# A change to a kernel

A Trainium2 kernel in raw Bass. Each change is traced through the code before it is run; then its result is given, and at the end why.

## The inputs

From the reference program:

~~~python
D_MODEL = 1024
BATCH = 1
SEQ = 512
DEPTH = 2
DEC_BATCH = 1
DEC_SEQ = 32
PAST_LEN = 256
CHUNK = 64
Q_BLOCK = 128
N_MEM = 256
MEM_HEADS = 4
MEM_HEAD = D_MODEL // MEM_HEADS
MEM_SCALE = MEM_HEAD ** -0.5
RG_WIDTH = D_MODEL // 4
RG_BLOCKS = 4
RG_BLOCK = RG_WIDTH // RG_BLOCKS
CONV_W = 4
LRU_C = 8.0
RW_HEADS = 4
RW_HEAD = 64
RW_WIDTH = RW_HEADS * RW_HEAD
RW_DECAY_LORA = 32
RW_A_LORA = 32
RW_G_LORA = 64
RW_IN = 3 * RW_WIDTH + RW_DECAY_LORA + RW_A_LORA + RW_G_LORA
RW_SPLITS = [RW_WIDTH, 2 * RW_WIDTH, 3 * RW_WIDTH, 3 * RW_WIDTH + RW_DECAY_LORA,
             3 * RW_WIDTH + RW_DECAY_LORA + RW_A_LORA]
GN_EPS = 64e-5
L2_EPS = 1e-12
MLA_HEADS = 8
QK_NOPE = 64
QK_ROPE = 32
V_HEAD = 64
Q_LORA = 256
KV_LORA = 128
MLA_IN = Q_LORA + KV_LORA + QK_ROPE
MLA_WIDTH = MLA_HEADS * V_HEAD
MLA_SCALE = (QK_NOPE + QK_ROPE) ** -0.5
ROPE_BASE = 10000.0
MIX_IN = 2 * RG_WIDTH + RW_IN + MLA_IN
MIX_SPLITS = [RG_WIDTH, 2 * RG_WIDTH, 2 * RG_WIDTH + RW_IN]
EPS = 1e-6
~~~

The reference program's inputs, by name, type and shape:

~~~text
x_prompt: float32 [1, 512, 1024]
x_sample: float32 [1, 32, 1024]
state_rg_conv: float32 [2, 1, 3, 256]
state_rg_h: float32 [2, 1, 256]
state_rw_shift: float32 [2, 1, 896]
state_rw_wkv: float32 [2, 1, 4, 64, 64]
cache_mla_ckv: float32 [2, 1, 256, 128]
cache_mla_krope: float32 [2, 1, 256, 32]
cache_mem_k: float32 [2, 1, 256, 4, 256]
cache_mem_v: float32 [2, 1, 256, 4, 256]
mem_prompt: float32 [1, 256, 1024]
norm_mix: float32 [2, 1024]
w_in: float32 [2, 1024, 1824]
rg_conv_w: float32 [2, 4, 256]
rg_conv_b: float32 [2, 256]
rg_wa: float32 [2, 4, 64, 64]
rg_ba: float32 [2, 256]
rg_wx: float32 [2, 4, 64, 64]
rg_bx: float32 [2, 256]
rg_lambda: float32 [2, 256]
rw_mu: float32 [2, 896]
rw_w0: float32 [2, 256]
rw_w2: float32 [2, 32, 256]
rw_a0: float32 [2, 256]
rw_a2: float32 [2, 32, 256]
rw_g2: float32 [2, 64, 256]
rw_k_k: float32 [2, 256]
rw_k_a: float32 [2, 256]
rw_r_k: float32 [2, 4, 64]
rw_gn_w: float32 [2, 256]
rw_gn_b: float32 [2, 256]
mla_q_norm: float32 [2, 256]
mla_kv_norm: float32 [2, 128]
mla_w_uq: float32 [2, 256, 8, 96]
mla_w_uk: float32 [2, 128, 8, 64]
mla_w_uv: float32 [2, 128, 8, 64]
w_out: float32 [2, 1024, 1024]
norm_mem: float32 [2, 1024]
norm_mem_kv: float32 [2, 1024]
mem_w_q: float32 [2, 1024, 4, 256]
mem_w_k: float32 [2, 1024, 4, 256]
mem_w_v: float32 [2, 1024, 4, 256]
mem_w_o: float32 [2, 4, 256, 1024]
norm_ffn: float32 [2, 1024]
ffn_w1: float32 [2, 1024, 4096]
ffn_w2: float32 [2, 4096, 1024]
norm_final: float32 [1024]
~~~

## The kernel

This version passes the check below. Parts that the changes do not touch are left out, as marked.

~~~python
import numpy as np
import concourse.bass as bass
from concourse import mybir
from contextlib import ExitStack
DEPTH, SEQ, DEC, PAST, D = 2, 512, 32, 256, 1024
T = SEQ + DEC
HALF = T // 2
KT = D // 128
MEM, MHEADS = 256, 4
RG_COLS, CONV = 2, 4
RGW = (CONV - 1) + SEQ + (CONV - 1) + DEC
XCW = RGW - (CONV - 1)
# ... lines 13 to 15 left out
CH = 64
# ... lines 17 to 20 left out
HEADS, NOPE, ROPE = 8, 64, 32
# ... lines 22 to 24 left out
KEYS = T + PAST
# ... lines 26 to 43 left out
for _name, _w in (("wa", 256), ("wx", 256), ("low", 256), ("uq", 2 * HEADS * 128),
                  ("uk", HEADS * NOPE), ("uv", HEADS * 64), ("ckv", PAST), ("kr", PAST), ("S0", 128)):
# ... lines 46 to 50 left out
for _name, _w in (("ident", 128), ("ones", 128), ("bones", 128), ("mask2", 256), ("lev", 7 * CH),
                  ("id64", CH), ("cos", T), ("sin", T), ("reset", FR), ("maskk", SEQ), ("g_final", 8)):
# ... lines 53 to 55 left out
IN = ["x6", "g0", "g1", "x2", "x3", "x0", "x1", "gate0", "gate1", "cq0", "cq1", "ckv", "x4", "x5", "kr"]
# ... lines 57 to 71 left out
def evac_value(layer, tile):
    eng = EVAC_ENGINE[STREAM[tile][0]]
    return eng, layer * EVAC_PER_LAYER[eng] + sum(
        EVAC_ENGINE[t[0]] == eng and t in EVACUATED for t in STREAM[:tile + 1])
OUTS = [("y_out", (128, 8, T)), ("last_out", (DEPTH, 128, 30)), ("wkv_out", (DEPTH, 128, 2, 2, 64)),
# ... lines 77 to 88 stand in the diff
    MEM_STEPS += [("score", _u), ("turn", _u - 1) if _u else ("", 0),
                  ("weigh", 4 * (_h - 1) + _b) if _h and _b < 4 else ("", 0)] + [("", 0)] * (_b == 4)
MEM_STEPS += [("turn", len(MUNITS) - 1)] + [("weigh", 4 * MHEADS - 4 + _i) for _i in range(4)]
DIVIDES = {_i + 2: _n for _i, (_kind, _n) in enumerate(MEM_STEPS) if _kind == "score"}
def chunks_of(g):
    return (0, 1) if g < NG - 1 else (0,)
LANES = [list(range(0, NG - 1, 2)), [NG - 1] + list(range(1, NG - 1, 2))]
def lane_of(g):
    return int(g in LANES[1])
def _rec_steps():
    lanes = []
    for groups in LANES:
        lane = []
        for g in groups:
            lane += [("tokens", g, 0), ("score_l", g, 0), ("score_m", g, 0), ("merge", g, 0)]
            for b in range(1, LEVELS):
                lane += [("cross", g, b), ("merge", g, b)]
            lane += [("solve", g, 0), ("blocks", g, 0)] + [("state", g, c) for c in chunks_of(g)]
        lanes.append(lane)
    alone = len(lanes[1]) - len(lanes[0]) - 3
    lanes[1], first = lanes[1][alone:], lanes[1][:alone]
    slots = [("factor", 0, i) for i in range(FACTOR_STEPS)] + first
    for pair in zip(*lanes):
        slots += pair
    return slots + lanes[1][-3:], FACTOR_STEPS + alone
# ... lines 114 to 120 stand in the diff
    for i in range(len(REC_STEPS)):
        order += "r"
        if i < FACTOR_STEPS:
            order += ("", "aaa", "aaa", "a", "a")[i]
        elif i < ALONE:
# ... lines 126 to 130 left out
    return order + "a" * (ATT_STEPS - order.count("a"))
TURNS = _turns()
PER_LAYER = {
# ... lines 134 to 139 left out
    "decay_cum": 1, "decay_exp": 1, "factors": 1,
    "tok_T": NG, "tok_out": NG, "score_l": NG, "score_l_out": NG, "score_m": NG, "score_m_out": NG,
    "cross": (LEVELS - 1) * NG, "cross_out": (LEVELS - 1) * NG, "merge": LEVELS * NG, "merge_out": LEVELS * NG,
    "mv": NG, "mv_out": NG, "solve": NG, "solve_out": NG, "blocks": NG, "blocks_out": NG,
# ... lines 144 to 151 stand in the diff
}
def build(nc, wall, lw_d, vec_d, cst_d, x_d, mem_d, mks_d, mvs_d, outs):
    F32, F32R = mybir.dt.float32, mybir.dt.float32r
    ALU = mybir.AluOpType
# ... lines 156 to 158 left out
    with ctx:
# ... lines 160 to 166 left out
        def carve(at, limit, **shapes):
            got = []
            for name, shape in shapes.items():
                col[name] = at
                got.append(place(name, at, (128,) + shape, F32)[(slice(None),) * (len(shape) + 1)])
# ... lines 172 to 176 left out
        xT, hT, ring, lw, vec, derv, cst, rs, stat, last_rows, mrs = carve(
            0, ARENA, xT=(8, T), hT=(8, T), ring=(RING, 8, 128), lw=(NLW,), vec=(DEPTH, NV), derv=(DEPTH, 12),
            cst=(NCST,), rs=(T,), stat=(64,), last_rows=(30,), mrs=(MEM,))
        FIX = col["end"]
        hL = place("hL", col["hT"], [128, 8, T], F32R)
# ... lines 182 to 185 left out
        xs, kk, cq, ckv, kr, rg, gate, raw, ell, bneg, aq, ak, aP, aPT = carve(
# ... lines 187 to 199 left out
        S, = carve(col["end"], MIX, S=(3, 2, CH))
# ... lines 201 to 204 left out
        LG, MG, XX, P, TK, BK = ([a, b] for a, b in zip(ctx0, ctx1))
# ... lines 206 to 216 left out
        PS = ctx.enter_context(nc.psum_tensor("PS", [128, 8 * 512], F32))
        def C(name, a, b, rows=slice(0, 128)):
            return cst[rows, CST[name] + a:CST[name] + b]
        def V(l, name, i=0):
            return vec[:, l, VEC[name] + i:VEC[name] + i + 1]
        def W(name, a, b, rows=slice(0, 128)):
            return lw[rows, LW[name] + a:LW[name] + b]
        def bc(ap, n):
            return ap.unsqueeze(1).to_broadcast([ap.shape[0], n, ap.shape[-1]])
        def plain(ap):
            return ap.bitcast(F32)
        def pair(ap, n=2):
            return ap.rearrange("p (a b) -> p a b", a=n)
        ident, ones, bones = (C(n, 0, 128) for n in ("ident", "ones", "bones"))
        rows_of = [slice(0, 64), slice(64, 128)]
        rope, swap, chunk_rows = slice(64, 96), slice(96, 128), slice(QKD, MKD)
# ... lines 233 to 237 left out
        def bank(i, a=0, b=512):
            return PS[:, i * 512 + a:i * 512 + b]
# ... lines 240 to 253 left out
        before = dict(sq_ready=8, sq_added=7, rms_sum=1, rms_rstd=1)
        def at(l, name, i=1):
            return before.get(name, 0) + l * PER_LAYER[name] + i
        def tile_no(l, st, i=0):
            return l * NT + TILE[(st, i)]
        def wait_tile(e, l, st, i):
            e.wait_ge(pe_done, tile_no(l, st, i) + 1)
        def wait_evac(e, l, st, i):
# ... lines 262 to 290 stand in the diff
            mine = [step for step in REC_STEPS if step[0] == kind]
# ... lines 292 to 297 stand in the diff
            left = list(programs)
            while left:
                left = [p for p in left if next(p, "end") != "end"]
        def values_bank(l, i):
            return 6 if i // 2 % 2 else 2 * (tile_no(l, "mv") % 2)
# ... lines 303 to 306 left out
        def _(e):
# ... lines 308 to 320 left out
            for k in range(8):
                e.wait_ge(y_ready, k + 1)
                e.dma_start(outs["y_out"][:, k, :], hT[:, k, :]).then_inc(stored["y"], 16)
            e.wait_ge(stored["y"], 16 * 8)
        @block.gpsimd
        def _(e):
# ... lines 327 to 336 left out
            for l in range(DEPTH):
# ... lines 338 to 345 left out
                e.tensor_copy(pair(last_rows[:, 26:30]), rh[:, :, SEQ - 1:T:DEC]).then_inc(s["rows_kept"], 1)
                for c, a in ((0, SEQ), (3, RGW - 3)):
                    e.tensor_copy(pair(last_rows[:, 14:26])[:, :, c:c + 3], rg[:, :, a:a + 3])
                wait_evac(e, l, "in", IN.index("x5"))
# ... lines 350 to 359 left out
                e.wait_ge(s["state_out"], at(l, "state_out", nth("state", NG - 1)))
# ... lines 361 to 387 left out
        def _(e):
            def mm(out, a, b, start=True, stop=True):
                return e.matmul(out, lhsT=a, rhs=b, start=start, stop=stop)
# ... lines 391 to 401 left out
            def beside_in(l, i):
                if i == 0:
                    rms(3 * l)
                elif i in (2, 3):
# ... lines 406 to 412 left out
                    rows = slice(32 * m, 32 * m + 32)
# ... lines 414 to 444 left out
            def dense_steps(l, st, group=None, h_from=0):
                for i in range(*((0, {"in": N_IN}.get(st, 8)) if group is None else (8 * group, 8 * group + 8))):
# ... lines 447 to 482 left out
                    if (st, i) == ("out", 1) and l == 0:
                        e.wait_ge(msq_added, 7)
                        mm(bank(6, 0, MEM), ones, msq[:, 0, :]).then_inc(mem_sum, 1)
# ... lines 486 to 490 left out
            for l in range(DEPTH):
                dense(l, "in", h_from=0)
                def part(out, a, b, start=True):
                    return e.matmul(out, lhsT=a, rhs=b, start=start, stop=True, skip_group_check=True)
                def tokens(g):
                    x, n = lane_of(g), 64 * len(chunks_of(g))
                    cols = slice(GRP * g, GRP * g + n)
                    e.wait_ge(s["factors"], at(l, "factors"))
                    i = LANES[x].index(g)
                    if i:
                        p = LANES[x][i - 1]
                        e.wait_ge(s["y_out"], at(l, "y_out", nth("state", p, chunks_of(p)[-1])))
                    for t in range(2):
                        e.transpose(bank(2 * x, 128 * t, 128 * t + 128)[0:n, :], xs[:, 4 + t, cols], ident)
                        e.transpose(bank(2 * x, 256 + 128 * t, 384 + 128 * t)[0:n, :], afr[:, 0, t, cols], ident)
                        e.transpose(bank(2 * x + 1, 128 * t, 128 * t + 128)[0:n, :], be[:, t, cols], ident)
                        last = e.transpose(bank(2 * x + 1, 256 + 128 * t, 384 + 128 * t)[0:n, :], ke[:, t, cols],
                                           ident)
                    last.then_inc(s["tok_T"], 1)
                def quads(g):
                    return [(h, c) for h, c in ((0, 0), (1, 1), (0, 1), (1, 0)) if c in chunks_of(g)]
                def score_l(g):
                    x = lane_of(g)
                    e.wait_ge(s["tok_out"], at(l, "tok_out", nth("tokens", g)))
                    for t in range(2):
                        for h, c in quads(g):
                            f = frames(g, c)
                            part(bank(2 * x + h, 128 * t, 128 * t + 128)[rows_of[c], :], bf[rows_of[h], t, f],
                                 afr[rows_of[h], :, t, f])
# ... lines 520 to 526 stand in the diff
                    x = lane_of(g)
                    e.wait_ge(s["score_l_out"], at(l, "score_l_out", nth("score_l", g)))
                    for t in range(2):
                        for h, c in quads(g):
                            f = frames(g, c)
                            last = part(bank(2 * x + h, 128 * t, 128 * t + 128)[rows_of[c], :], kf[rows_of[h], t, f],
                                        afr[rows_of[h], :, t, f])
                    last.then_inc(s["score_m"], 1)
# ... lines 535 to 564 stand in the diff
                            for h in range(2):
                                for c in chunks_of(g):
                                    r, v = rows_of[c], 2 * t + h
                                    last = part(bank(2 * x + 1, 256 + 64 * v, 320 + 64 * v)[r, :],
                                                MG[x][r, 2 * h + t, 0:64], TK[x][r, 0, 64 * v:64 * v + 64])
                        last.then_inc(s["mv"], 1)
                def solve(g):
                    x = lane_of(g)
                    e.wait_ge(s["merge_out"], at(l, "merge_out", nth("merge", g, LEVELS - 1)))
                    e.wait_ge(s["mv_out"], at(l, "mv_out", nth("solve", g)))
                    for t in range(2):
                        for h in range(2):
                            for c in chunks_of(g):
                                r, v = rows_of[c], 2 * t + h
                                last = part(bank(2 * x, 128 * v, 128 * v + 128)[r, :], XX[x][r, 1, 2 * h + t, :],
                                            TK[x][r, 1:3, 64 * v:64 * v + 64])
                    last.then_inc(s["solve"], 1)
                def blocks(g):
                    x = lane_of(g)
                    e.wait_ge(s["solve_out"], at(l, "solve_out", nth("solve", g)))
                    WY = TK[x][:, 1:3, :].rearrange("p a (b n) -> p (a b) n", b=2)
                    for t in range(2):
                        for i, (h, c) in enumerate(quads(g)):
                            r, v, w = rows_of[c], 2 * t + h, 2 * h + t
                            o = bank(2 * x + c)[rows_of[h], :]
                            tok = [m[r, 64 * v:64 * v + 64] for m in (TK[x][:, 0, :], BK[x][:, 0, :], BK[x][:, 1, :])]
                            V, B, Ke = tok
                            part(o[:, 128 + 64 * t:192 + 64 * t], Ke, V, t == 0)
                            part(o[:, 64 * t:64 * t + 64], WY[r, v, 0:64], B, False)
                            part(o[:, 256 + 64 * t:320 + 64 * t], WY[r, v, 0:64], LG[x][r, w, 64:128], False)
                            part(o[:, 384 + 64 * t:448 + 64 * t], V, MG[x][r, w, 64:128], False)
                        for h, c in quads(g):
                            r, v, w = rows_of[c], 2 * t + h, 2 * h + t
                            o = bank(2 * x + c)[rows_of[h], :]
                            part(o[:, 128 + 64 * t:192 + 64 * t], BK[x][r, 0, 64 * v:64 * v + 64], WY[r, v, 64:128],
                                 False)
                            last = part(o[:, 384 + 64 * t:448 + 64 * t], WY[r, v, 64:128], LG[x][r, w, 64:128], False)
                    last.then_inc(s["blocks"], 1)
                def state(g, c):
                    x, n = lane_of(g), 2 * g + c
                    e.wait_ge(s["blocks_out"], at(l, "blocks_out", nth("blocks", g)))
                    if 0 < n < NCH - 1:
                        e.wait_ge(s["state_out"], at(l, "state_out", nth("state", (n - 1) // 2, (n - 1) % 2)))
# ... lines 608 to 616 left out
                def recurrence():
                    for kind, g, b in REC_STEPS:
# ... lines 619 to 624 left out
                        elif kind == "cross":
                            cross(g, b)
# ... lines 627 to 634 left out
                        yield
                    yield from group_norm()
                def group_norm():
# ... lines 638 to 640 left out
                    yield
# ... lines 642 to 644 left out
                    yield
                    e.wait_ge(s["gn_rstd"], at(l, "gn_rstd"))
                    for t in range(2):
                        last = halves(Q(t), W("low", 128 * t, 128 * t + 128, rows_of[1]), xs[64:128, 6, 0:T])
                    last.then_inc(s["g_out"], 1)
                    yield
                def project(n):
# ... lines 652 to 675 stand in the diff
                        nk = 128 * b + 128
                        mm(o[:, 0:nk], aq[0:MKD, h % 2, 128 * b:128 * b + 128],
                           ak[0:MKD, h % 2, 0:nk]).then_inc(s["a_score"], 1)
                    else:
                        mm(o[0:DEC, 0:KEYS - SEQ], aq[0:QKD, h % 2, SEQ:T],
                           ak[0:QKD, h % 2, SEQ:KEYS]).then_inc(s["a_score"], 1)
                def turn(u):
                    h, b = UNITS[u]
                    e.wait_ge(s["a_norm"], at(l, "a_norm", u + 1))
                    if u:
                        e.wait_ge(s["a_T_out"], at(l, "a_T_out", u))
                    if b < 4:
                        for j in range(b + 1):
                            last = e.transpose(bank(6, 128 * j, 128 * j + 128),
                                               aP[:, u % 2, 128 * j:128 * j + 128], ident)
                    else:
                        e.transpose(bank(6, 0, DEC)[0:DEC, :], aP[0:DEC, u % 2, 0:DEC], ident[0:DEC, 0:DEC])
                        for j in range(2):
                            last = e.transpose(bank(6, 128 * j + 128, 128 * j + 128 + DEC),
                                               aP[0:DEC, u % 2, DEC + 128 * j:DEC + 128 * j + 128],
                                               ident[0:DEC, 0:DEC])
                    last.then_inc(s["a_T"], 1)
# ... lines 698 to 713 stand in the diff
                                      aPT[:, u % 2, 128 * j + 128:128 * j + 128 + DEC], False, j == 1)
# ... lines 715 to 732 stand in the diff
                    yield
# ... lines 734 to 740 stand in the diff
                    src = ckv[:, 128 * n:128 * n + (128 if n < 4 else DEC)] if n < 5 else \
                        W("ckv", 128 * (n - 5), 128 * (n - 4))
                    wait_bank(e, l, ("v", n))
                    mm(bank(bank_of(("v", n)))[0:src.shape[-1], :], src, W("uv", 0, 512)).then_inc(s["v_mm"], 1)
# ... lines 745 to 750 left out
                def attention_mem():
                    for kind, n in MEM_STEPS:
                        if kind == "score":
# ... lines 754 to 761 left out
                            m = 128 if b < 4 else DEC
                            keys = mkp if b < 4 else mks
                            for j in range(2):
                                last = mm(bank(4 + u % 2, 0, MEM)[0:m, :], mq[:, 2 * h + j, 128 * b:128 * b + m],
                                          keys[:, 2 * h + j, :], j == 0, j == 1)
                            last.then_inc(s["m_score"], 1)
                        elif kind == "turn":
                            u, m = n, 128 if MUNITS[n][1] < 4 else DEC
# ... lines 770 to 796 left out
        def _(e):
            steps = 0
            def act(out, in_, f, **kw):
                return e.activation(out, in_, f, **kw)
# ... lines 801 to 805 left out
            def split(n):
# ... lines 807 to 809 left out
                act(wH[:, n % SPLIT], ring[:, n % RING], ACT.Copy).then_inc(w_hi, 1)
# ... lines 811 to 824 left out
            def scaled_hi(l, gain, k):
                act(hH[:, k, :], xT[:, k, :], ACT.Copy, scale=V(l, gain, k)).then_inc(s["h_hi"], 1)
            def mixed_hi(src, k):
                act(hH[:, k, :], src[:, k, :], ACT.Copy).then_inc(s["h_hi"], 1)
# ... lines 829 to 837 left out
            for l in range(DEPTH):
                for i in range(N_IN):
# ... lines 840 to 888 left out
                    elif i == 12:
                        wait_evac(e, l, "in", IN.index("ckv"))
                        act(lat_sq[:, 0:2, :], cq, ACT.Square)
                        act(lat_sq[:, 2, :], ckv, ACT.Square).then_inc(s["lat_sq"], 1)
# ... lines 893 to 897 left out
                def decays():
                    e.wait_ge(s["decay_cum"], at(l, "decay_cum"))
                    act(decay.rearrange("p n t -> p t n"),
                        Lc.rearrange("p t (n i) -> p t n i", i=CH)[:, :, :, CH - 1], ACT.Exp, scale=-1.0)
# ... lines 902 to 905 left out
                def tokens_out(g):
                    x, r = lane_of(g), live(g)
                    e.wait_ge(s["tok_T"], at(l, "tok_T", nth("tokens", g)))
                    act(TK[x][r, 0:2, :], pair(bank(2 * x))[r], ACT.Copy)
                    act(BK[x][r], pair(bank(2 * x + 1))[r], ACT.Copy).then_inc(s["tok_out"], 1)
# ... lines 911 to 920 stand in the diff
                    x, r = lane_of(g), live(g)
                    e.wait_ge(s["solve"], at(l, "solve", nth("solve", g)))
                    act(TK[x][r, 1:3, :], pair(bank(2 * x))[r], ACT.Copy).then_inc(s["solve_out"], 1)
                def recurrence():
                    for kind, g, b in REC_STEPS:
                        if kind == "factor" and b == 2:
# ... lines 927 to 933 left out
                        yield
                    yield from group_norm()
                def group_norm():
                    e.wait_ge(s["gn_mean"], at(l, "gn_mean"))
                    act(ell[:, :, 0:T], yrw[:, :, 0:T], ACT.Square).then_inc(s["gn_sq"], 1)
                    yield
# ... lines 940 to 944 left out
                    yield
                    yield
                    e.wait_ge(stored["wkv"], 32 * (l + 1))
                    split(tile_no(l, "out", 0))
                    split(tile_no(l, "out", 1))
                    yield
                def nope_out(n):
# ... lines 952 to 958 stand in the diff
                def keys_out(n):
# ... lines 960 to 967 stand in the diff
                    h, b = UNITS[u]
                    e.wait_ge(s["a_T"], at(l, "a_T", u + 1))
                    if b < 4:
                        last = act(aPT[:, u % 2, 0:128 * b + 128], bank(6, 0, 128 * b + 128), ACT.Copy)
                    else:
                        act(aPT[0:DEC, u % 2, 0:DEC], bank(6, 0, DEC)[0:DEC, :], ACT.Copy)
                        last = act(pair(aPT[:, u % 2, 128:384])[:, :, 0:DEC],
                                   pair(bank(6, 128, 384))[:, :, 0:DEC], ACT.Copy)
                    last.then_inc(s["a_T_out"], 1)
                def head_out(u):
                    h, b = UNITS[u]
# ... lines 979 to 1010 stand in the diff
                    if j == 5:
                        e.wait_ge(s["rg_done"], at(l, "rg_done"))
                    n = DEC if j == 4 else 128
                    e.wait_ge(s["v_mm"], at(l, "v_mm", j + 1))
                    act(values(j)[0:n, :], bank(bank_of(("v", j)))[0:n, :], ACT.Copy).then_inc(s["v_out"], 1)
# ... lines 1016 to 1018 left out
                e.wait_ge(s["a_o"], at(l, "a_o", 40))
                for k in range(8):
                    mixed_hi(hT if k >= 2 else rgo, k)
                for i in range(8):
# ... lines 1023 to 1033 left out
                    if i == 5:
                        e.wait_ge(s["mem_scaled"], at(l, "mem_scaled"))
                        act(memH[:, :, :], mem32, ACT.Copy).then_inc(s["mem_hi"], 1)
                    wait_evac(e, l, "out", i)
                    square(3 * l + 1, i)
                for st in ("mk", "mv"):
                    for i in range(8):
# ... lines 1041 to 1050 left out
                        if st == "mk":
                            act(mkp[:, i, :], bank(2 * (tile_no(l, st, i) % 2), 0, 256),
                                ACT.Copy).then_inc(evac["act"], 1)
                        else:
                            o = values_bank(l, i) * 512
                            act(mvp[:, :, 128 * i - 128:128 * i + 128], pair(PS[:, o:o + 1024])[:, :, 0:256],
                                ACT.Copy).then_inc(evac["act"], 1)
# ... lines 1058 to 1063 left out
                def attention_mem():
                    for kind, n in MEM_STEPS:
# ... lines 1066 to 1071 left out
                        elif kind == "turn":
# ... lines 1073 to 1075 left out
                            act(mPT[:, h % 2, :, 128 * b:128 * b + m], pair(bank(6, 0, 256))[:, :, 0:m],
                                ACT.Copy).then_inc(s["m_T_out"], 1)
                        elif kind == "weigh":
                            a, b = ((0, SEQ), (SEQ, T))[n % 2]
                            e.wait_ge(s["m_pv"], at(l, "m_pv", n + 1))
                            act(oT[:, n // 2, a:b], bank(7, 0, b - a), ACT.Copy).then_inc(s["m_o"], 1)
# ... lines 1082 to 1115 left out
        def _(e):
# ... lines 1117 to 1171 left out
            for l in range(DEPTH):
# ... lines 1173 to 1178 left out
                for i, name in enumerate(IN):
# ... lines 1180 to 1184 left out
                    if name[0] == "x":
                        tt(raw[:, t, 1:1 + SEQ], ps[:, 0:SEQ], rs[:, 0:SEQ], ALU.mult)
                        tt(raw[:, t, 2 + SEQ:RWW], ps[:, SEQ:T], rs[:, SEQ:T], ALU.mult).then_inc(evac["dve"], 1)
# ... lines 1188 to 1203 left out
                    elif name == "ckv":
                        tt(ckv, ps, rs, ALU.mult).then_inc(evac["dve"], 1)
                    elif name == "kr":
                        tt(kr[rope, :], ps[rope, :], C("cos", 0, T, rope), ALU.mult)
                        tt(aq[rope, 0, :], ps[swap, :], C("sin", 0, T, swap), ALU.mult).then_inc(evac["dve"], 1)
# ... lines 1209 to 1213 left out
                    else:
                        tt(rg[:, t, 3:3 + SEQ], ps[:, 0:SEQ], rs[:, 0:SEQ], ALU.mult)
                        tt(rg[:, t, 6 + SEQ:RGW], ps[:, SEQ:T], rs[:, SEQ:T], ALU.mult).then_inc(evac["dve"], 1)
# ... lines 1217 to 1265 left out
                    elif i == 12:
# ... lines 1267 to 1271 left out
                        stt(ckv, ckv, V(l, "kv_norm"), lat_r[:, 1, :], ALU.mult, ALU.mult).then_inc(s["ckv_n"], 1)
# ... lines 1273 to 1281 left out
                def decay_sums(i):
                    if i == 0:
                        for t in range(2):
                            ins = e.tensor_tensor_scan(Lc[:, t, :], C("reset", 0, FR), ell[:, t, :], 0.0, ALU.mult,
# ... lines 1286 to 1289 left out
                    by_chunk = lambda m: m.rearrange("p t (n i) -> p (t n) i", i=CH)
                    end = by_chunk(Lc)[:, :, CH - 1:CH].to_broadcast([128, 2 * NCH, CH])
# ... lines 1292 to 1300 left out
                    tt(bf, bneg, bf, ALU.mult)
                    tt(afr[:, 1, :, :], xs[:, 0:2, :], afr[:, 1, :, :], ALU.mult).then_inc(s["factors"], 1)
                def score_l_out(g):
                    x, r = lane_of(g), live(g)
# ... lines 1305 to 1321 stand in the diff
                    e.wait_ge(s["solve"], at(l, "solve", nth("solve", g)))
                    n = len(chunks_of(g))
                    d = decay[:, 2 * g:2 * g + n, :].rearrange("p c t -> p (c t)")
                    link(tt(P[x][:, 0:2 * n, :], bc(C("id64", 0, CH), 2 * n),
                            d.unsqueeze(2).to_broadcast([128, 2 * n, CH]), ALU.mult))
                def blocks_out(g):
                    x, n = lane_of(g), len(chunks_of(g))
                    e.wait_ge(s["blocks"], at(l, "blocks", nth("blocks", g)))
                    AD, rp = halves_of(XX[x])
                    tt(XX[x][:, 0, 0:2 * n, :].rearrange("p (c t) n -> p c (t n)", t=2), two_banks(x, 0, 128)[:, 0:n, :],
                       P[x][:, 0:2 * n, :].rearrange("p (c t) n -> p c (t n)", t=2), ALU.add)
                    for c in chunks_of(g):
                        ins = tt(rp[:, c, :, :], pair(bank(2 * x + c, 256, 384)), afr[:, 1, :, frames(g, c)], ALU.add)
                    ins.then_inc(s["blocks_out"], 1)
                def states_out(g, c):
                    x, n = lane_of(g), 2 * g + c
                    e.wait_ge(s["state_mm"], at(l, "state_mm", nth("state", g, c)))
                    m = min(CH, T - CH * n)
                    e.tensor_copy(S[:, 2 if n == NCH - 1 else (n + 1) % 2, :, :], pair(bank(2 * x + c, 128, 256))).then_inc(s["state_out"], 1)
                    e.tensor_copy(yrw[:, :, CH * n:CH * n + m], pair(bank(2 * x + c, 384, 512))[:, :, 0:m])\
                        .then_inc(s["y_out"], 1)
                def recurrence():
                    for kind, g, b in REC_STEPS:
# ... lines 1345 to 1347 left out
                        elif kind == "score_l":
                            score_l_out(g)
                        elif kind == "score_m":
                            score_m_out(g)
                        elif kind == "cross":
                            cross_out(g, b)
# ... lines 1354 to 1359 left out
                        yield
                    yield from group_norm()
                def group_norm():
# ... lines 1363 to 1366 left out
                    yield
                    yield
# ... lines 1369 to 1375 left out
                    for t in range(2):
                        ins = tt(hT[:, 2 + t, :], Q(t), yrw[:, t, 0:T], ALU.mult)
                    ins.then_inc(s["rw_y"], 1)
                    yield
                    split(tile_no(l, "out", 0))
                    split(tile_no(l, "out", 1))
                    yield
                def queries_out(n):
# ... lines 1384 to 1390 stand in the diff
                    tt(q[rope, :], ps[rope, :], C("cos", a, b, rope), ALU.mult)
                    tt(rs[rope, a:b], ps[swap, :], C("sin", a, b, swap), ALU.mult).then_inc(s["q_read"], 1)
                    e.wait_ge(s["q_read"], at(l, "q_read", i))
                    tt(q[rope, :], q[rope, :], rs[rope, a:b], ALU.add).then_inc(s["q_out"], 1)
# ... lines 1395 to 1405 left out
                def size(b):
                    return (128, 128 * b + 128) if b < 4 else (DEC, KEYS - SEQ)
                def attention():
                    for j in range(2):
                        e.tensor_copy(ak[rope, j, 0:T], kr[rope, :])
# ... lines 1411 to 1423 stand in the diff
                    yield
                weave(recurrence(), attention())
                for k in range(8):
                    mixed_lo(l, 8, hT if k >= 2 else rgo, k)
# ... lines 1428 to 1445 left out
                def queries_mem():
                    for i in range(8):
                        for k in range(8):
# ... lines 1449 to 1453 left out
                            yield
# ... lines 1455 to 1501 left out
            for k in range(8):
                stt(hT[:, k, :], xT[:, k, :], C("g_final", k, k + 1), rs, ALU.mult, ALU.mult).then_inc(y_ready, 1)
# ... lines 1504 to 1508 left out
def _constants(norm_final):
    f = np.float32
    c = np.zeros((128, NCST), f)
    def put(name, a, rows=slice(0, 128)):
# ... lines 1513 to 1515 left out
    same = row // CH == col // CH
# ... lines 1517 to 1540 left out
def kernel(**inputs):
# ... lines 1542 to 1546 left out
    def rows(m):
# ... lines 1548 to 1555 left out
    def put(name, at, m, r=slice(0, 128)):
# ... lines 1557 to 1615 left out
    last = o["last_out"]
# ... lines 1617 to 1623 left out
    ckv = o["ckv_out"].transpose(0, 2, 1)[:, None]
    kr = o["kr_out"].transpose(0, 2, 1)[:, None]
    mk = o["memk_out"].transpose(0, 3, 2, 1).reshape(L, 1, MEM, 4, 256)
    mv = o["memv_out"].transpose(0, 2, 1, 3).reshape(L, 1, MEM, 4, 256)
# ... lines 1628 to 1630 left out
~~~

## The check

Each version is built for the chip and then run in the instruction-level simulator with its race detector on. The run must end, and the outputs must be finite and agree with the reference within bounds. A version can fail by a data race, a semaphore race, a deadlock, NaN or inf, wrong values, a read of memory that it has not written, or a refusal by the build. The simulator fills memory that was never written with NaN and refuses most reads of bytes that still belong to an earlier tile.

## Change 1, to the kernel above

~~~diff
--- before.py
+++ after.py
@@ -77,12 +77,14 @@
         ("ckv_out", (DEPTH, 128, T)), ("kr_out", (DEPTH, ROPE, T)),
         ("memk_out", (DEPTH, 128, 8, MEM)), ("memv_out", (DEPTH, 128, 2, D))]
 UNITS = [(h, b) for h in range(HEADS) for b in range(5)]
-PIECES = [(0, 256), (256, 512), (512, T)]
-USES = [("v", j) for j in range(5)] + [("p", 3), ("p", 4), ("v", 5), ("v", 6), ("p", 0), ("p", 1), ("p", 2)]
+PIECES = [(0, T // 2), (T // 2, T), (0, T // 2), (T // 2, T), (T, KEYS)]
+USES = [("v", j) for j in range(5)] + [("p", p) for p in (2, 3, 4)] + [("v", 5), ("v", 6), ("p", 0), ("p", 1)]
+FIRST = len(USES)
 for _u, (_h, _b) in enumerate(UNITS):
-    USES.append(("s", _u))
+    USES += [("s", _u)] + [("w", _u - 2)] * (_u > 1)
     if _h + 1 < HEADS:
         USES.append(("p", 5 * (_h + 1) + _b))
+USES += [("w", len(UNITS) - 2), ("w", len(UNITS) - 1)]
 MUNITS = [(h, b) for h in range(MHEADS) for b in range(5)]
 MEM_STEPS = [("", 0)] * 18
 for _u, (_h, _b) in enumerate(MUNITS):
@@ -114,7 +116,7 @@
 LEVELS = 6
 FACTOR_STEPS = 5
 REC_STEPS, ALONE = _rec_steps()
-ATT_STEPS = 3 + 2 * len(UNITS) + 1
+ATT_STEPS = 2 + 2 * len(UNITS) + 1
 NORM_STEPS = 4
 def _turns():
     order = ""
@@ -144,8 +146,8 @@
     "state_mm": NCH, "state_out": NCH, "y_out": NCH,
     "gn_sum": 4, "gn_mean": 1, "gn_sq": 1, "gn_rstd": 1, "g_out": 1, "rw_y": 1,
     "lat_sq": 1, "lat_sum": 1, "lat_rstd": 1, "cq_n": 1, "ckv_n": 1, "kr_ready": 1,
-    "v_mm": 7, "v_out": 7, "q_mm": 3 * HEADS, "q_read": 3 * HEADS, "nope_out": 3 * HEADS, "q_out": 3 * HEADS, "k_mm": 2 * HEADS,
-    "k_out": 2 * HEADS,
+    "v_mm": 7, "v_out": 7, "q_mm": 2 * HEADS, "q_read": 2 * HEADS, "nope_out": 2 * HEADS, "q_out": 2 * HEADS, "k_mm": 3 * HEADS,
+    "k_out": 3 * HEADS,
     "a_score": 40, "a_max": 40, "a_exp": 40, "a_norm": 40, "a_T": 40, "a_T_out": 40, "a_pv": 40, "a_o": 40,
     "m_score": 20, "m_max": 20, "m_exp": 20, "m_norm": 20, "m_T": 20, "m_T_out": 20, "m_pv": 16, "m_o": 16,
     "mem_scaled": 1, "mem_hi": 1, "memn": 1, "hid_sq": 32, "hid_hi": 32, "hid_lo": 32,
@@ -262,29 +264,36 @@
             eng, v = evac_value(l, TILE[(st, i)])
             e.wait_ge(evac[eng], v)
         def bank_of(use):
-            return 4 + USES.index(use) % 2
+            i = USES.index(use)
+            return 4 + (i % 2 if i < FIRST else use[0] != "s")
         def values(j):
             return av[:, (j + 2) % 7, :]
         def wait_bank(e, l, use):
-            i = USES.index(use)
-            if i < 2:
+            same = [u for u in USES[:USES.index(use)] if bank_of(u) == bank_of(use)]
+            if not same:
                 return
-            kind, n = USES[i - 2]
+            kind, n = same[-1]
             if kind == "v":
                 e.wait_ge(s["v_out"], at(l, "v_out", n + 1))
             elif kind == "s":
                 e.wait_ge(s["a_exp"], at(l, "a_exp", n + 1))
-            elif n % 5 < 3:
-                e.wait_ge(s["q_read"], at(l, "q_read", 3 * (n // 5) + n % 5 + 1))
-                e.wait_ge(s["nope_out"], at(l, "nope_out", 3 * (n // 5) + n % 5 + 1))
+            elif kind == "w":
+                e.wait_ge(s["a_o"], at(l, "a_o", n + 1))
+            elif n % 5 < 2:
+                e.wait_ge(s["q_read"], at(l, "q_read", 2 * (n // 5) + n % 5 + 1))
+                e.wait_ge(s["nope_out"], at(l, "nope_out", 2 * (n // 5) + n % 5 + 1))
             else:
-                e.wait_ge(s["k_out"], at(l, "k_out", 2 * (n // 5) + n % 5 - 2))
+                e.wait_ge(s["k_out"], at(l, "k_out", 3 * (n // 5) + n % 5 - 1))
         def weave(recurrence, attention):
             for turn in TURNS:
                 next(recurrence if turn == "r" else attention, None)
             for program in (recurrence, attention):
                 for _ in program:
                     pass
+        def weighed(n):
+            return bank(5, 0, n)
+        def crossed(x, a=0, b=256):
+            return bank(7, 256 * x + a, 256 * x + b)
         def two_banks(x, a, b, rows=slice(0, 128)):
             return PS[rows, 1024 * x:1024 * x + 1024].rearrange("p (h n) -> p h n", h=2)[:, :, a:b]
         def nth(kind, g, b=0):
@@ -292,6 +301,8 @@
             return mine.index((kind, g, b)) + 1
         def live(g):
             return slice(0, 64 * len(chunks_of(g)))
+        def far(g):
+            return slice(0, 128) if len(chunks_of(g)) == 2 else rows_of[1]
         def frames(g, c):
             return slice(GRP * g + CH * c, GRP * g + CH * c + CH)
         def in_turn(*programs):
@@ -520,7 +531,7 @@
                     for t in range(2):
                         for h, c in quads(g):
                             f = frames(g, c)
-                            last = part(bank(2 * x + h, 256 + 64 * t, 320 + 64 * t)[rows_of[c], :],
+                            last = part(bank(2 * x + h, 256 + 64 * t, 320 + 64 * t)[rows_of[1 - c], :],
                                         afr[rows_of[h], 0, t, f], bf[rows_of[h], t, f])
                     last.then_inc(s["score_l"], 1)
                 def score_m(g):
@@ -535,30 +546,36 @@
                 def cross(g, b):
                     x = lane_of(g)
                     e.wait_ge(s["merge_out"], at(l, "merge_out", nth("merge", g, b - 1)))
+                    if nth("cross", g, b) > 1:
+                        e.wait_ge(s["cross_out"], at(l, "cross_out", nth("cross", g, b) - 1))
                     for w in range(4):
                         for c in chunks_of(g):
                             r = rows_of[c]
-                            last = part(bank(2 * x + 1, 64 * w, 64 * w + 64)[r, :], LG[x][r, w, 0:64],
+                            last = part(crossed(x, 64 * w, 64 * w + 64)[rows_of[1 - c], :], LG[x][r, w, 0:64],
                                         XX[x][r, 0, w, :])
                     last.then_inc(s["cross"], 1)
                 def merge(g, b):
                     x = lane_of(g)
                     if b == 0:
                         e.wait_ge(s["score_m_out"], at(l, "score_m_out", nth("score_m", g)))
+                        for c in range(2):
+                            q = rows_of[1 - c]
+                            unit = ident[q, CH * (1 - c):CH * (1 - c) + CH], bc(C("id64", 0, CH, q), 4)
+                            part(pair(bank(2 * x, 0, 256), 4)[rows_of[c]], *unit)
+                            part(pair(bank(2 * x + 1, 0, 256), 4)[q], *unit)
                         for c in chunks_of(g):
-                            r = rows_of[c]
-                            unit = ident[r, CH * c:CH * c + CH]
-                            part(pair(bank(2 * x), 8)[r], unit, bc(C("id64", 0, CH, r), 8))
-                            part(bank(2 * x, 0, 256)[r, :], unit, P[x][r].rearrange("p a b -> p (a b)"), False)
+                            q = rows_of[1 - c]
+                            part(bank(2 * x, 0, 256)[rows_of[c], :], ident[q, CH * (1 - c):CH * (1 - c) + CH],
+                                 P[x][q].rearrange("p a b -> p (a b)"), False)
                     else:
                         e.wait_ge(s["cross_out"], at(l, "cross_out", nth("cross", g, b)))
                     for w in range(4):
                         for c in chunks_of(g):
-                            r = rows_of[c]
+                            r, q = rows_of[c], rows_of[1 - c]
                             if 0 < b < LEVELS - 1:
-                                part(bank(2 * x, 64 * w, 64 * w + 64)[r, :], XX[x][r, 1, w, :], P[x][r, w, :], False)
-                            last = part(bank(2 * x, 256 + 64 * w, 320 + 64 * w)[r, :], P[x][r, w, :],
-                                        XX[x][r, 1, w, :] if b else C("id64", 0, CH, r), False)
+                                part(bank(2 * x, 64 * w, 64 * w + 64)[r, :], XX[x][q, 1, w, :], P[x][q, w, :], False)
+                            last = part(bank(2 * x + 1, 64 * w, 64 * w + 64)[q, :], P[x][q, w, :],
+                                        XX[x][q, 1, w, :] if b else C("id64", 0, CH, q), False)
                     last.then_inc(s["merge"], 1)
                     if b == LEVELS - 1:
                         for t in range(2):
@@ -652,24 +669,21 @@
                     h, p = n // 5, n % 5
                     wait_bank(e, l, ("p", n))
                     o = bank(bank_of(("p", n)))
-                    if p < 3:
-                        a, b = PIECES[p]
+                    a, b = PIECES[p]
+                    if p < 2:
                         for k in range(2):
                             last = mm(o[:, 0:b - a], W("uq", (k * HEADS + h) * 128, (k * HEADS + h + 1) * 128),
                                       cq[:, k, a:b], k == 0, k == 1)
                         last.then_inc(s["q_mm"], 1)
-                    elif p == 3:
-                        mm(o[0:64, :], W("uk", 64 * h, 64 * h + 64), ckv[:, 0:SEQ]).then_inc(s["k_mm"], 1)
                     else:
-                        mm(o[0:64, 0:DEC], W("uk", 64 * h, 64 * h + 64), ckv[:, SEQ:T])
-                        mm(o[0:64, DEC:DEC + PAST], W("uk", 64 * h, 64 * h + 64),
-                           W("ckv", 0, PAST)).then_inc(s["k_mm"], 1)
+                        mm(o[0:64, 0:b - a], W("uk", 64 * h, 64 * h + 64),
+                           ckv[:, a:b] if p < 4 else W("ckv", 0, PAST)).then_inc(s["k_mm"], 1)
                 def score(u):
                     h, b = UNITS[u]
                     if b == 0:
-                        e.wait_ge(s["q_out"], at(l, "q_out", 3 * h + 3))
-                        e.wait_ge(s["nope_out"], at(l, "nope_out", 3 * h + 3))
-                        e.wait_ge(s["k_out"], at(l, "k_out", 2 * h + 2))
+                        e.wait_ge(s["q_out"], at(l, "q_out", 2 * h + 2))
+                        e.wait_ge(s["nope_out"], at(l, "nope_out", 2 * h + 2))
+                        e.wait_ge(s["k_out"], at(l, "k_out", 3 * h + 3))
                     wait_bank(e, l, ("s", u))
                     o = bank(bank_of(("s", u)))
                     if b < 4:
@@ -698,16 +712,15 @@
                 def weigh(u):
                     h, b = UNITS[u]
                     e.wait_ge(s["a_T_out"], at(l, "a_T_out", u + 1))
-                    if u >= 1:
-                        e.wait_ge(s["a_o"], at(l, "a_o", u))
+                    wait_bank(e, l, ("w", u))
                     rows = rows_of[h % 2]
                     if b < 4:
-                        o = bank(7, 0, 128)[rows, :]
+                        o = weighed(128)[rows, :]
                         for j in range(b + 1):
                             last = mm(o, values(j)[:, 64 * h:64 * h + 64], aPT[:, u % 2, 128 * j:128 * j + 128],
                                       j == 0, j == b)
                     else:
-                        o = bank(7, 0, DEC)[rows, :]
+                        o = weighed(DEC)[rows, :]
                         mm(o, values(4)[0:DEC, 64 * h:64 * h + 64], aPT[0:DEC, u % 2, 0:DEC], True, False)
                         for j in range(2):
                             last = mm(o, values(5 + j)[:, 64 * h:64 * h + 64],
@@ -715,18 +728,18 @@
                     last.then_inc(s["a_pv"], 1)
                 def attention():
                     e.wait_ge(s["cq_n"], at(l, "cq_n"))
-                    for p in range(3):
+                    for p in range(2):
                         project(p)
                         yield
                     for u, (h, b) in enumerate(UNITS):
                         score(u)
-                        if u:
-                            turn(u - 1)
+                        if u >= 2:
+                            weigh(u - 2)
                         yield
                         if h + 1 < HEADS:
                             project(5 * (h + 1) + b)
-                        if u >= 2:
-                            weigh(u - 2)
+                        if u:
+                            turn(u - 1)
                         yield
                     turn(len(UNITS) - 1)
                     weigh(len(UNITS) - 2)
@@ -734,7 +747,7 @@
                     weigh(len(UNITS) - 1)
                 e.wait_ge(s["ckv_n"], at(l, "ckv_n"))
                 e.wait_ge(s["bonus"], at(l, "bonus", 2))
-                for kind, n in USES[:9]:
+                for kind, n in USES[:FIRST - 2]:
                     if kind == "p":
                         project(n)
                         continue
@@ -911,10 +924,14 @@
                 def merged_out(g, b):
                     x, r = lane_of(g), live(g)
                     e.wait_ge(s["merge"], at(l, "merge", nth("merge", g, b)))
-                    i = b == LEVELS - 1
-                    act(XX[x][r, i:2, :, :].rearrange("p a b n -> p (a b) n"),
-                        pair(bank(2 * x, 256 * i, 512), 8 - 4 * i)[r], ACT.Copy).then_inc(s["merge_out"], 1)
-                    if i:
+                    if b < LEVELS - 1:
+                        act(XX[x].rearrange("p a b n -> p a (b n)"), two_banks(x, 0, 256), ACT.Copy)\
+                            .then_inc(s["merge_out"], 1)
+                    else:
+                        for c in chunks_of(g):
+                            last = act(XX[x][rows_of[c], 1, :, :], pair(bank(2 * x + 1, 0, 256), 4)[rows_of[1 - c]],
+                                       ACT.Copy)
+                        last.then_inc(s["merge_out"], 1)
                         e.wait_ge(s["mv"], at(l, "mv", nth("solve", g)))
                         act(TK[x][r, 2, :], bank(2 * x + 1, 256, 512)[r, :], ACT.Copy).then_inc(s["mv_out"], 1)
                 def solved_out(g):
@@ -952,7 +969,7 @@
                     h, p = n // 5, n % 5
                     if h >= 2:
                         e.wait_ge(s["a_score"], at(l, "a_score", 5 * (h - 1)))
-                    e.wait_ge(s["q_mm"], at(l, "q_mm", 3 * h + p + 1))
+                    e.wait_ge(s["q_mm"], at(l, "q_mm", 2 * h + p + 1))
                     a, b = PIECES[p]
                     act(aq[0:64, h % 2, a:b], bank(bank_of(("p", n)), 0, b - a)[0:64, :],
                         ACT.Copy).then_inc(s["nope_out"], 1)
@@ -960,8 +977,8 @@
                     h = n // 5
                     if h >= 2:
                         e.wait_ge(s["a_score"], at(l, "a_score", 5 * (h - 1)))
-                    e.wait_ge(s["k_mm"], at(l, "k_mm", 2 * h + n % 5 - 2))
-                    a, b = (0, SEQ) if n % 5 == 3 else (SEQ, KEYS)
+                    e.wait_ge(s["k_mm"], at(l, "k_mm", 3 * h + n % 5 - 1))
+                    a, b = PIECES[n % 5]
                     act(ak[0:64, h % 2, a:b], bank(bank_of(("p", n)), 0, b - a)[0:64, :],
                         ACT.Copy).then_inc(s["k_out"], 1)
                 def turned_out(u):
@@ -979,32 +996,32 @@
                     n = 128 if b < 4 else DEC
                     e.wait_ge(s["a_pv"], at(l, "a_pv", u + 1))
                     rows = rows_of[h % 2]
-                    act(hT[rows, 4 + h // 2, 128 * b:128 * b + n], bank(7, 0, n)[rows, :],
+                    act(hT[rows, 4 + h // 2, 128 * b:128 * b + n], weighed(n)[rows, :],
                         ACT.Copy).then_inc(s["a_o"], 1)
                 def attention():
-                    for p in range(3):
+                    for p in range(2):
                         nope_out(p)
                         yield
                     for u, (h, b) in enumerate(UNITS):
                         n, nk = (128, 128 * b + 128) if b < 4 else (DEC, KEYS - SEQ)
+                        if u >= 2:
+                            head_out(u - 2)
                         e.wait_ge(s["a_max"], at(l, "a_max", u + 1))
                         act(aP[0:n, u % 2, 0:nk], bank(bank_of(("s", u)), 0, nk)[0:n, :], ACT.Exp, scale=MLA_SCALE,
                             bias=stat[0:n, 18 + u % 2:19 + u % 2],
                             accum_out=stat[0:n, 20 + u % 2:21 + u % 2]).then_inc(s["a_exp"], 1)
+                        yield
+                        if h + 1 < HEADS:
+                            (nope_out if b < 2 else keys_out)(5 * (h + 1) + b)
                         if u:
                             turned_out(u - 1)
-                        yield
-                        if h + 1 < HEADS:
-                            (nope_out if b < 3 else keys_out)(5 * (h + 1) + b)
-                        if u >= 2:
-                            head_out(u - 2)
                         yield
                     turned_out(len(UNITS) - 1)
                     head_out(len(UNITS) - 2)
                     yield
                     head_out(len(UNITS) - 1)
                 e.wait_ge(s["rows_kept"], at(l, "rows_kept", 2))
-                for kind, j in USES[:9]:
+                for kind, j in USES[:FIRST - 2]:
                     if kind == "p":
                         keys_out(j)
                         continue
@@ -1305,17 +1322,18 @@
                     e.wait_ge(s["score_l"], at(l, "score_l", nth("score_l", g)))
                     tt(pair(LG[x].rearrange("p a n -> p (a n)"))[r], two_banks(x, 0, 256, r),
                        bc(C("mask2", 0, 256, r), 2)[:, :, :], ALU.mult)
-                    tt(pair(P[x].rearrange("p a n -> p (a n)"))[r], two_banks(x, 256, 384, r),
-                       bc(C("lev", 0, 128, r), 2), ALU.mult).then_inc(s["score_l_out"], 1)
+                    q = far(g)
+                    tt(pair(P[x].rearrange("p a n -> p (a n)"))[q], two_banks(x, 256, 384, q),
+                       bc(C("lev", 0, 128, q), 2), ALU.mult).then_inc(s["score_l_out"], 1)
                 def score_m_out(g):
                     x, r = lane_of(g), live(g)
                     e.wait_ge(s["score_m"], at(l, "score_m", nth("score_m", g)))
                     tt(pair(MG[x].rearrange("p a n -> p (a n)"))[r], two_banks(x, 0, 256, r),
                        bc(C("mask2", 0, 256, r), 2), ALU.mult).then_inc(s["score_m_out"], 1)
                 def cross_out(g, b):
-                    x, r = lane_of(g), live(g)
+                    x, r = lane_of(g), far(g)
                     e.wait_ge(s["cross"], at(l, "cross", nth("cross", g, b)))
-                    tt(P[x][r], pair(bank(2 * x + 1, 0, 256), 4)[r], bc(C("lev", CH * b + CH, CH * b + 2 * CH, r), 4),
+                    tt(P[x][r], pair(crossed(x), 4)[r], bc(C("lev", CH * b + CH, CH * b + 2 * CH, r), 4),
                        ALU.mult).then_inc(s["cross_out"], 1)
                 def diagonals(g):
                     x = lane_of(g)
@@ -1384,7 +1402,7 @@
                     h, p = n // 5, n % 5
                     if h >= 2:
                         e.wait_ge(s["a_score"], at(l, "a_score", 5 * (h - 1)))
-                    i = 3 * h + p + 1
+                    i = 2 * h + p + 1
                     e.wait_ge(s["q_mm"], at(l, "q_mm", i))
                     a, b = PIECES[p]
                     q, ps = aq[:, h % 2, a:b], bank(bank_of(("p", n)), 0, b - a)
@@ -1411,13 +1429,13 @@
                         e.tensor_copy(ak[rope, j, T:KEYS], W("kr", 0, PAST, rope))
                         e.tensor_copy(aq[chunk_rows, j, :], C("cos", 0, T, chunk_rows))
                         e.tensor_copy(ak[chunk_rows, j, 0:SEQ], C("maskk", 0, SEQ, chunk_rows))
-                    for p in range(3):
+                    for p in range(2):
                         queries_out(p)
                         yield
                     for u, (h, b) in enumerate(UNITS):
                         maximum(u, "a", *size(b), MLA_SCALE, bank_of(("s", u)))
                         yield
-                        if h + 1 < HEADS and b < 3:
+                        if h + 1 < HEADS and b < 2:
                             queries_out(5 * (h + 1) + b)
                         normalise(u, "a", aP, *size(b))
                         yield
~~~

### Trace

1. The hunks in order.
 - PIECES/USES: queries in 2 pieces, keys in 3, "w" uses added, `FIRST` = 12.
 - ATT_STEPS: 3 becomes 2.
 - PER_LAYER: `q_mm`, `q_read`, `nope_out`, `q_out` at 2 per head; `k_mm`, `k_out` at 3.
 - Helpers: `bank_of` (scores bank 4, "w" and "p" bank 5), `wait_bank`, `weighed` (bank 5), `crossed` (bank 7, 256 columns per lane), `far`.
 - `score_l`: the P product goes to `rows_of[1 - c]`.
 - `cross` and `merge`: cross moves to bank 7, the X product moves from bank 2x columns 256:512 to bank 2x+1 columns 0:256.
 - `project`, `score`, `weigh`, PE `attention`: pieces, banks, order.
 - ACT: `merged_out`, `nope_out`, `keys_out`, `head_out`, `attention`.
 - DVE: `score_l_out` and `cross_out` on `far(g)`, `queries_out`, `attention`.

2. Piece sizes. T = 544 and KEYS = 800, so PIECES is (0,272), (272,544), (0,272), (272,544), (544,800). All are at most 272 fp32 columns, inside a 512-column bank. For `p` = 4 the operand is `W("ckv", 0, PAST)`, 256 columns, matching. `k_mm` waits use `3 * h + n % 5 - 1`: p = 2 gives 1, p = 4 gives 3. Query counts 1 and 2 per head agree with `2 * h + p + 1`. Closed.

3. Before the attention loop. USES[0:12] is v0–v4, p2, p3, p4, v5, v6, p0, p1, alternating banks 4 and 5. `USES[:FIRST - 2]` is the first ten, in both PE and ACT; p0 and p1 are then issued by the two steps `for p in range(2)`. p0 is index 10 (bank 4), p1 index 11 (bank 5). Score 0 in bank 4 waits for p0's `q_read` and `nope_out`. Closed.

4. Does the bank 5 rotation deadlock? At u = 2 the PE issues score(2) (after `a_exp` 2), weigh(0), project, turn(1). weigh(0) needs `a_T_out` 1; turn(0) was issued at u = 1 and ACT's `turned_out(0)` runs at u = 1. Its `wait_bank` predecessor is the project of u = 1, p6, whose reads are at u = 1. The project of u = 2 waits for `a_o` 1, made by ACT's `head_out(0)`, which stands before exp(2). PE and USES have the same order s, w, p. At the end, turn(39) waits for `a_T_out` 39, given by `turned_out(38)` at u = 39; weigh(38) waits for w37 and weigh(39) for w38. No cycle is found.

5. Are the two-deep buffers still safe? `turned_out(u-1)` overwrites `aPT[(u-1) % 2]`, last read by weigh(u-3). ACT's `head_out(u-2)` earlier in that turn waited for `a_pv` u-1, beyond it. exp(u) overwrites `aP[u % 2]`, read by turn(u-2), whose `a_T` was waited for in `turned_out(u-2)`. Closed by those waits.

6. Bank 7 is shared by both lanes. Can lane 0's cross matmuls write columns 0:256 while VectorE reads lane 1's 256:512? The new `e.wait_ge(s["cross_out"], at(l, "cross_out", nth("cross", g, b) - 1))` makes each cross wait for the previous cross's read across both lanes. Closed for all crosses after the first. What used bank 7 before the first cross is in left-out lines, or in the memory attention, and is not judged.

7. Row swap. For c = 0, `score_l` writes P at rows 64:128, read through `far(g)`. Cross from rows r writes `rows_of[1 - c]`, and merge takes `P[x][q]` with `XX[x][q, 1, ...]`, both on q. The last group has one chunk: `far` is rows 64:128. The unit matmuls at b = 0 cover both halves (`for c in range(2)`), so `merged_out`, which copies all 128 rows while b < 5, reads only written PSUM. P and XX of the active half are written first. Whether the "lev" constant repeats per half is left out. No unwritten read is seen.

8. Accumulation bits. At b = 0 each bank and row half gets one start=True unit matmul, all others there use `False`. Cross, with start=True, no longer lies in bank 2x+1, so it cannot clear the bits of X between levels. The mv matmuls start True in bank 2x+1 only after the last X accumulation, and the skill's PSUM page says a start clears bits and not data. Values survive.

9. Which engine reads bank 2x+1 after the last merge? For b = 5 the PE writes `part(bank(2 * x + 1, 64 * w, 64 * w + 64)[q, :], ...)`, then `last.then_inc(s["merge"], 1)`, and then directly, under `if b == LEVELS - 1:` and `for t in range(2):`, the mv matmuls into `bank(2 * x + 1, 256 + 64 * v, 320 + 64 * v)[r, :]`. These are consecutive lines: the merge hunk ends at the `for t` line and the next printed line is `for h in range(2):`. No wait stands between.
 ACT's `merged_out` waits only for `merge`, then runs `act(XX[x][rows_of[c], 1, :, :], pair(bank(2 * x + 1, 0, 256), 4)[rows_of[1 - c]], ACT.Copy)`. It waits for `mv` only afterwards. So ACT reads bank 2x+1, both row halves, while PE may write the same bank in both halves.

10. Does something else order them? For group 0 (x = 0) the bank is 1. mv matmuls read `MG[x]` and `TK[x][r, 0, ...]`, ready long before; their only order is PE program order after merge. `merge_out` is waited for in `solve`, after mv has been issued. Eight small matmuls follow the increment, and ACT's copy becomes ready on that same increment. Nothing orders the two.
 Before the change ACT read `bank(2 * x, 256 * i, 512)`, bank 2x, while mv wrote bank 2x+1, so they were apart. Columns 0:256 and 256:512 are disjoint, but the Trainium skill's PSUM page states that a TensorE write and a ScalarE read in one bank and 32-partition quadrant collide even at disjoint columns, and that guarding must be by bank and quadrant.

11. Extent of the finding. Groups 0 to 3 have both chunks, so read rows 0:128 and written rows 0:128 coincide. Only group 4 escapes: X is in rows 64:128 and mv in rows 0:64. Earlier levels escape as well, since the following cross waits for `merge_out`.

12. Forecast. Attention's rotation and the row swap close on the printed waits. The unordered pair in bank 2x+1 is the fault met first, in the first layer's first two-chunk group to finish its last merge, as a PSUM bank conflict. Doubt remains only over whether the detector counts disjoint columns or the accesses happen not to overlap; the added cross wait suggests that bank sharing matters here. A data race is forecast.

Verdict before the run: it fails with a data race (chance of passing: 15 in 100).

### Result

The version failed with a data race.

~~~text
PsumBankConflict: PSUM bank conflict (core 0): Activation READ(PS) and the earlier PE WRITE(PS) both use PSUM bank 1, partitions 64-95, and nothing orders them: the earlier instruction is PE instruction #1317 and engine Activation is only synchronized with PE instructions through #1309.
Prior Instruction I-2432 :  PE Matmult out=[dt.float32@PS_set+263104:[[4096, 64], [1, 64]]] in=[dt.float32@TK_99_set+49344:[[768, 64], [1, 64]], dt.float32@MG_96_set+33152:[[512, 64], [1, 64]]] start_tensor_calc=True stop_tensor_calc=True tile_size=(64, 64) tile_position=(64, 64)  update:S[mv]++1
Current Instruction I-16622 : ACT Activation wait:S[merge]>=16 out=[dt.float32@XX_97_set+256:[[512, 64], [1, 256]]] in=[dt.float32@PS_set+262656:[[4096, 64], [1, 256]], 0, 1, 0] func=ActivationFunctionType.Copy 
~~~

## Trying a fix

Steps 9 to 11 of the trace found this fault. I-16622 is the last `merged_out` copy of group 0, lane 0, in bank 1; its `merge` count of 16 recounts to that step. I-2432 is the `mv` product in that bank, which no earlier wait covers.

~~~diff
--- before.py
+++ after.py
@@ -929,9 +929,9 @@
                             .then_inc(s["merge_out"], 1)
                     else:
+                        e.wait_ge(s["mv"], at(l, "mv", nth("solve", g)))
                         for c in chunks_of(g):
                             last = act(XX[x][rows_of[c], 1, :, :], pair(bank(2 * x + 1, 0, 256), 4)[rows_of[1 - c]],
                                        ACT.Copy)
                         last.then_inc(s["merge_out"], 1)
-                        e.wait_ge(s["mv"], at(l, "mv", nth("solve", g)))
                         act(TK[x][r, 2, :], bank(2 * x + 1, 256, 512)[r, :], ACT.Copy).then_inc(s["mv_out"], 1)
                 def solved_out(g):
~~~

With the `mv` wait ahead of the copies, both reads of bank 2x+1 follow every PE write there. The PE issues these products directly after the merge without waiting for `merge_out`, so no cycle arises, and all counts stay. The start flags of `mv` clear bits, not the X data in columns 0:256. What remains is a second fault hidden by the first, likely around bank 7 or constants in left-out lines. Chance of passing: 77 in 100.

The patched version passed the check.

The pass confirms that the moved `mv` wait closes the pair without a deadlock; the patched version was not run on a chip. Group 0's last `merged_out` makes two copies of X: I-16622 is the first of them, for c = 0, which reads from partition 64 and writes from partition 0. The patch cures the fault and gives up only the overlap of X's copy with the mv products. By the printed waits a PE wait for `merge_out` before them would also serve (not run). The forecast's "every PE write there" holds up to mv: `blocks` writes that bank later, behind `solve_out`. No run tested other hunks alone.

## Why change 1 failed

The mv lines also stood in the original kernel. There ACT read bank 2x while PE wrote bank 2x+1, so different banks protected them, not a wait.

The message reports the unordered pair, and the Trainium skill's PSUM page gives the rule: a TensorE write and a ScalarE read in one bank and quadrant at the same time collide, raise an error and can corrupt the read. The copy of X on a chip could come out wrong when the two overlap in time (not run).

The trace in hindsight. Steps 9 and 10 decided it, and they hold. The recount confirms eight matmuls after the `merge` increment and group 0 as the first two-chunk group to finish its last merge. The result settles step 12's doubt: disjoint columns count in the checker. Step 6 left earlier users of bank 7, and step 7 the "lev" constant, to left-out lines; the patched version's pass shows no fault there. Step 11 takes groups 0 to 3 as two-chunk, though `NG` is not printed; 544 frames in chunks of 64 make it likely. The trace named no second fault, and none showed.

To carry over. When a change moves a PSUM result to another bank, list every write the PE issues after the increment its reader waits for, up to the PE's next wait that follows that read, and compare by bank and 32-partition quadrant, not by columns. A write that shares both needs a wait on one side or the other.
